# A change to a kernel

A Trainium2 kernel in raw Bass. Each change is traced through the code before it is run; then its result is given, and at the end why.

## The inputs

From the reference program:

~~~python
D_MODEL = 1024
BATCH = 1
SEQ = 512
DEPTH = 2
DEC_BATCH = 8
DEC_SEQ = 4
PAST_LEN = 1024
PAGE_SIZE = 128
M_HEADS = 4
M_HEAD_DIM = D_MODEL // 8
M_WIDTH = M_HEADS * M_HEAD_DIM
CONV_WIDTH = 4
M_CHUNK = 64
A_HEAD_DIM = 64
A_HEADS = (D_MODEL // 2) // A_HEAD_DIM
A_KV_HEADS = A_HEADS // 2
A_GROUP = A_HEADS // A_KV_HEADS
A_WIDTH = A_HEADS * A_HEAD_DIM
A_KV_WIDTH = A_KV_HEADS * A_HEAD_DIM
IDX_HEADS = 8
IDX_DIM = 64
TOPK_MAX = 256
Q_BLOCK = 128
ROPE_THETA = 10000.0
D_FF = ((8 * D_MODEL // 3 + 255) // 256) * 256
NORM_EPS = 1e-6
PROJ_SPLITS = (M_WIDTH, M_WIDTH, M_WIDTH, M_WIDTH, M_HEADS, M_HEADS,
               A_WIDTH, A_KV_WIDTH, A_KV_WIDTH, IDX_HEADS * IDX_DIM, IDX_DIM, IDX_HEADS)
D_IN = sum(PROJ_SPLITS)
MIX_WIDTH = M_WIDTH + A_WIDTH
kernel_name = "hybrid_mlstm_dsa_decoder_step"
_drawn_inputs = setup_inputs
def setup_inputs(seed: int = 0) -> dict:
    key = jax.random.key(seed)
    ks = jax.random.split(key, 24)
    n_pages = PAST_LEN // PAGE_SIZE
    n_used = DEC_BATCH * n_pages
    n_pool = n_used + n_used // 4
    def nrm(k, shape, scale=1.0):
        return scale * jax.random.normal(k, shape, jnp.float32)
    page_table = jax.random.permutation(ks[5], n_pool)[:n_used].reshape(DEC_BATCH, n_pages).astype(jnp.int32)
    b_gate = jnp.concatenate([nrm(ks[13], (DEPTH, M_HEADS), 0.1),
                              3.0 + nrm(ks[14], (DEPTH, M_HEADS), 0.5)], axis=-1)
    return {
        "x_prompt": nrm(ks[0], (BATCH, SEQ, D_MODEL)),
        "x_sample": nrm(ks[1], (DEC_BATCH, DEC_SEQ, D_MODEL)),
        "cache_k": nrm(ks[2], (DEPTH, n_pool, PAGE_SIZE, A_KV_HEADS, A_HEAD_DIM)),
        "cache_v": nrm(ks[3], (DEPTH, n_pool, PAGE_SIZE, A_KV_HEADS, A_HEAD_DIM)),
        "cache_kidx": nrm(ks[4], (DEPTH, n_pool, PAGE_SIZE, IDX_DIM)),
        "page_table": page_table,
        "state_C": nrm(ks[6], (DEPTH, DEC_BATCH, M_HEADS, M_HEAD_DIM, M_HEAD_DIM), 0.1),
        "state_n": nrm(ks[7], (DEPTH, DEC_BATCH, M_HEADS, M_HEAD_DIM), 0.1),
        "state_m": nrm(ks[8], (DEPTH, DEC_BATCH, M_HEADS)),
        "state_conv": nrm(ks[9], (DEPTH, DEC_BATCH, CONV_WIDTH - 1, 2 * M_WIDTH)),
        "g_mix": 1.0 + nrm(ks[10], (DEPTH, D_MODEL), 0.1),
        "w_in": nrm(ks[11], (DEPTH, D_MODEL, D_IN), D_MODEL ** -0.5),
        "conv_w": nrm(ks[12], (DEPTH, CONV_WIDTH, 2 * M_WIDTH), CONV_WIDTH ** -0.5),
        "b_gate": b_gate,
        "g_mout": 1.0 + nrm(ks[15], (DEPTH, M_WIDTH), 0.1),
        "g_q": 1.0 + nrm(ks[16], (DEPTH, A_HEAD_DIM), 0.1),
        "g_k": 1.0 + nrm(ks[17], (DEPTH, A_HEAD_DIM), 0.1),
        "w_out": nrm(ks[18], (DEPTH, MIX_WIDTH, D_MODEL), MIX_WIDTH ** -0.5),
        "g_ffn": 1.0 + nrm(ks[19], (DEPTH, D_MODEL), 0.1),
        "w_gate_up": nrm(ks[20], (DEPTH, D_MODEL, 2 * D_FF), D_MODEL ** -0.5),
        "w_down": nrm(ks[21], (DEPTH, D_FF, D_MODEL), D_FF ** -0.5),
    }
def setup_inputs(seed=0):
    import zlib
    import numpy as np
    out = dict(_drawn_inputs(seed))
    spreads = {}
    factors = {'g_q': 2.869}
    for name, (base, spread) in spreads.items():
        noise = np.random.default_rng([zlib.crc32(name.encode()), seed]).standard_normal(out[name].shape)
        drawn = base * np.exp(spread * noise) if base else spread * noise
        out[name] = __import__('jax').numpy.asarray(drawn.astype(out[name].dtype))
    for name, factor in factors.items():
        out[name] = (out[name] * factor).astype(out[name].dtype)
    return out
~~~

## The kernel

This version passes the check below. Parts that the changes do not touch are left out, as marked.

~~~python
from contextlib import ExitStack
import concourse.bass as bass
from concourse import mybir
F32 = mybir.dt.float32
F32R = mybir.dt.float32r
F16 = mybir.dt.float16
I32 = mybir.dt.int32
ACT = mybir.ActivationFunctionType
ALU = mybir.AluOpType
AX = mybir.AxisListType
P = 128
D = 1024
KT = D // P
SEQ = 512
DB, DT = 8, 4
NS = DB * DT
T = SEQ + NS
HALF = T // 2
# ... lines 19 to 24 left out
MH = 4
KVH, QH, IH, HD = 4, 8, 8, 64
DFF = 2816
FT = DFF // P
EPS = 1e-6
NEG = -1e30
GONE = -3e38
KEYS = PAST + NS
TOPK_P, TOPK_S = 128, 256
QUARTER = PAST // 4
CUT_TESTS = 32
AP_STEPS = 5
HEADS = (0, 2, 1, 3, 4, 6, 5, 7)
CUT_STEPS = (2, 4, 8, 10, 12, 14, 18, 20, 22)
CUT_STATE = len(CUT_STEPS)
CUT_KEYS = CUT_STATE + 9
PICK_STEPS = (3, 7, 13, 17, 23)
# ... lines 42 to 47 stand in the diff
         + [("tok", c, 512) for c in (IQ, AQ, AK, MV, MO)]
         + [("conv", MQ, 512), ("conv", MK, 512)]
         + [("out", 0, 512), ("out", 512, 512)] + [("ffn", 256 * j, 256) for j in range(FT // 2)]
         + [("down", P * j, P) for j in range(KT)])
CONV0 = 1 + 5 * 5
OUT0 = CONV0 + 8
FFN0 = OUT0 + 8
DOWN0 = FFN0 + 2 * FT
SLOTS = {"small": 1, "tok": 5, "conv": 4, "out": 4, "ffn": 4, "down": 1}
EARLY = 3
ROWS_AT, FOLD_AT = 4, (None, 1, 1, 1, 6)
SMALL = [(0, 64, IK), (64, 68, MI), (68, 76, IK + 64), (76, 96, 0), (96, 100, MI + MH)]
ROW_KEY, ROW_IN, ROW_W, ROW_FORGET, NSMALL = 0, 64, 68, 96, 100
# ... lines 61 to 65 left out
CONST = [("ident", P), ("ones", P), ("cos", 160), ("sin", 160), ("bcm", NS), ("blk", DB), ("rep", 2 * P),
         ("sel", MH * P), ("newpen", NS), ("pen0", P)]
# ... lines 68 to 72 left out
def build(nc, A, O):
    ctx = ExitStack()
    with ctx:
# ... lines 76 to 108 left out
        s_sscore = sem("sscore")
# ... lines 110 to 130 left out
        s_conv_silu = sem("conv_silu")
# ... lines 132 to 135 left out
        s_dec_copied = sem("dec_copied")
# ... lines 137 to 154 left out
        s_kicopy = sem("kicopy")
# ... lines 156 to 162 left out
        s_s_dt = sem("s_dt")
# ... lines 164 to 177 left out
        s_pt_copied = sem("pt_copied")
# ... lines 179 to 211 left out
        s_sscore_copied = sem("sscore_copied")
        s_s_small = sem("s_small")
# ... lines 214 to 231 left out
        s_dve_chain = sem("dve_chain")
# ... lines 233 to 238 left out
        x = sb("x", KT * T)
        rawr = sb("rawr", 3 * 576)
# ... lines 241 to 256 left out
        negM = sb("negM", T, MH)
# ... lines 258 to 264 left out
        with ExitStack() as mixing:
            ring, proj, xn, cq, qk2, R4 = (mixing.enter_context(nc.sbuf_tensor(name, [P, cols], F32)) for name, cols in (
                ("ring", 2 * 4096),
                ("proj", 13860),
                ("xn", KT * T),
                ("cq", KT * T),
                ("qk2", KT * T),
                ("R4", 4224)))
        ring_low, h_high, x_high, x_low, w_split_even, w_split_odd = (ctx.enter_context(nc.sbuf_tensor(name, [P, cols], F32R)) for name, cols in (
            ("ring_low", 2 * 4096), ("h_high", 13860), ("x_high", KT * T), ("x_low", KT * T), ("w_split_even", KT * T), ("w_split_odd", 4096)))
        psum = ctx.enter_context(nc.psum_tensor("psum", [P, 8 * 512], F32))
        def ps(bank, n=1):
            return psum[:, 512 * bank:512 * (bank + n)]
        def const(name, rows=P):
            a, n = CAT[name]
            return con[0:rows, a:a + n]
        ident, ones = const("ident"), const("ones")
# ... lines 282 to 286 left out
        sq2v = proj[:, 8720:8720 + KT * T].rearrange("p (k t) -> p k t", k=KT)
        rstd_in, rstd_conv = R4[:, 0:T], x[:, 1024:1024 + T]
        x_spill = nc.dram_tensor("x_spill", (P, KT * T), F32).ap()
# ... lines 290 to 300 left out
        qk = proj[:, 3600:7440].rearrange("p (t h d) -> p t h d", t=5, h=12)
# ... lines 302 to 304 left out
        hid = proj[:, 0:FT * T].rearrange("p (f t) -> p f t", f=FT)
        htok = proj[:, 400:2960].rearrange("p (t h d) -> p t h d", t=5, h=MH)
        kw = xn[:, 0:2560].rearrange("p (t h d) -> p t h d", t=5, h=MH)
        raw = [rawr[:, 576 * (m % 3):576 * (m % 3) + 576] for m in range(8)]
# ... lines 309 to 315 left out
        gr = ([rawr[0:MH, T * r:T * r + T] for r in range(3)]
              + [proj[0:MH, 8720 + T * r:8720 + T * r + T] for r in range(4)])
# ... lines 318 to 320 left out
        rm, ra = pen[0:MH, 0:T], pen[0:MH, T:2 * T]
# ... lines 322 to 342 left out
        sds = small[0:NS, 0:P].rearrange("p (h t) -> p h t", h=MH)
        dec_bc = small[:, 256:288]
# ... lines 345 to 356 left out
        s_pt = [buf.rearrange("p (g c) -> p g c", g=9) for buf in (proj[:, 11824:12976], rawr[:, 0:1152])]
        s_value = (ps(7)[:, 0:256], ps(0)[:, 0:256])
        s_logit = (psum[:, 0:KEYS], psum[:, 3 * 512 - NS:3 * 512 - NS + KEYS])
        small_ss = rawr[:, 1024:1084].rearrange("p (t h) -> p t h", t=5)
# ... lines 361 to 363 left out
        winter = tiny[0:MH, 10:42]
        decT = tiny[0:8, 42:46]
        acol = gcols[:, 0:60].rearrange("p (t q h) -> p t q h", t=5, q=3)
# ... lines 367 to 388 left out
        def sig(f):
            return rawr[:, T * (f % 2):T * (f % 2) + T].rearrange("p (h t) -> p h t", h=2)
# ... lines 391 to 397 left out
        rstd_ffn = pen[:, 0:T]
        hh = h_high[:, 0:FT * T].rearrange("p (f t) -> p f t", f=FT)
        def hid_low(f):
            buf, c = (x_high, T * f) if f < 8 else (x_low, T * (f - 8)) if f < 16 else (w_split_odd, T * (f - 16))
            return buf[:, c:c + T]
# ... lines 403 to 416 left out
        small_slab = rawr[:, 0:KT * NSMALL].rearrange("p (k n) -> p k n", k=KT)
        small_high, small_low = (w_split_odd[:, c:c + KT * NSMALL].rearrange("p (k n) -> p k n", k=KT) for c in (768, 768 + KT * NSMALL))
        small_rows = proj[0:NSMALL, 3600:3600 + T]
# ... lines 420 to 457 left out
        def sync_layer(block, l):
            @block.sync
            def _(sp):
# ... lines 461 to 481 left out
                sp.dma_start(pen[0:MH, 0:2 * T], A["gate_rows"][:, :]).then_inc(s_gate_in, 16)
# ... lines 483 to 515 left out
                sp.dma_start(O["k_p"][lay, 0, :, :, :].rearrange("a (t p) h d -> p (a t) (h d)", p=P), qk[:, 0:4, 8:12, :].rearrange("p t h d -> p t (h d)")).then_inc(s_kv_stored, 16)
                sp.dma_start(O["k_s"][lay, :, :, :, :].rearrange("a b t h d -> (a b t) (h d)"), qk[0:NS, 4, 8:12, :].rearrange("p h d -> p (h d)")).then_inc(s_kv_stored, 16)
# ... lines 518 to 520 left out
                sp.dma_start(negM_rows, negM[:, 0:SEQ]).then_inc(s_negm_bc, 16)
# ... lines 522 to 534 left out
                sp.wait_ge(s_a_s, 4 * QH)
# ... lines 536 to 575 left out
        def pool_layer(block, l):
            @block.gpsimd
            def _(pool):
# ... lines 579 to 665 left out
                pool.wait_ge(s_pv, 4 * QH)
                pool.memset(pen_wide, 0.0)
                pool.memset(kiT[:, :], 0.0).then_inc(s_prepared, 1)
                def mask_keys(h):
                    pool.tensor_tensor(kmask.rearrange("p (b d) -> p b d", b=DB), kw[0:NS, 4, h, :].unsqueeze(1).broadcast_to([NS, DB, P]),
                                       const("blk", NS).unsqueeze(2).broadcast_to([NS, DB, P]), ALU.mult).then_inc(s_kmask_ready, 1)
# ... lines 672 to 674 left out
                pool.wait_ge(s_dec_copied, 1)
                for h in range(MH):
                    pool.tensor_tensor(c0[:, :, h, :], c0[:, :, h, :], dec_bc[:, DB * h:DB * h + DB].unsqueeze(2).broadcast_to([P, DB, P]), ALU.mult)\
# ... lines 678 to 712 left out
        def act_layer(block, l):
            @block.scalar
            def _(act):
                chain = [0]
                def step(ins):
                    chain[0] += 1
                    ins.then_inc(s_act_chain, 1)
                    act.wait_ge(s_act_chain, chain[0])
# ... lines 721 to 745 left out
                def conv_silu(m):
                    act.wait_ge(s_conv_z, m + 1)
                    row, new = conv_row(m), conv_samples(m)
                    act.activation(row[:, 0:SEQ], row[:, 0:SEQ], ACT.Silu)
                    if m < MH:
                        act.wait_ge(s_prepared, 3)
                        act.activation(own_queries(m), new, ACT.Silu)
                    act.activation(row[:, SEQ:T].rearrange("p (b t) -> p b t", b=DB), new, ACT.Silu).then_inc(s_conv_silu, 1)
                def place_history(m):
                    if m == 0:
                        act.wait_ge(s_qk_ready, 1)
                    if m >= 3:
                        act.wait_ge(s_conv_z, m - 2)
# ... lines 759 to 765 stand in the diff
                        act.wait_ge(s_a_max, n + 1)
                        if h == 0 and j >= 2:
# ... lines 768 to 773 stand in the diff
                        act.wait_ge(s_pt_turned, m + 1)
                        if m >= 2:
                            act.wait_ge(s_pv, m - 1)
                        act.activation(a_pt[m % 2][:, 0:w], ps(6)[:, 0:w], ACT.Copy).then_inc(s_pt_copied, 1)
                for k in range(KT):
                    act.wait_ge(s_xn_scaled, k + 1)
                    act.activation(xh[:, k, :], xgv[:, k, :], ACT.Copy).then_inc(s_xn_high, 1)
                    act.activation(sq1v[:, k, :], xv[:, k, :], ACT.Square).then_inc(s_sq1, 1)
                rstd_of(5, s_sum1, s_rstd1, rstd_in.rearrange("p (h t) -> p h t", h=2))
                act.wait_ge(s_rstd_cols, 1)
                act.wait_ge(s_gate_read, 1)
                step(act.activation(gr[2], gr[1], ACT.Abs))
                step(act.activation(gr[2], gr[2], ACT.Exp, scale=-1.0))
                act.activation(gr[2], gr[2], ACT.Ln, bias=1.0).then_inc(s_gate_log, 1)
                token_parts = [[(0, 512, qi[:, :, 0:8, :])],
                               [(256 * a, 256, qk[:, :, 4 * a:4 * a + 4, :].rearrange("p t (c b) d -> p t b c d", c=2)) for a in range(2)],
                               [(0, 256, qk[:, :, 8:12, :]), (256, 256, va)], [(0, 512, mv[:, :, :, 0:P])], [(0, 512, mo)]]
# ... lines 791 to 795 left out
                act.activation(gr[5][:, 0:SEQ], gr[0][:, 0:SEQ], ACT.Exp, bias=negM[:, SEQ - 1:SEQ])
                act.activation(gr[5][:, SEQ:T], gr[5][:, SEQ:T], ACT.Exp)
                act.activation(winter, winter, ACT.Exp).then_inc(s_gate_exps, 1)
# ... lines 799 to 809 left out
                def head_rstd(h0, h1, part):
                    act.wait_ge(s_qk_sums, part)
                    sums = [small_ss[0:rows, t, h0:h1] for rows, t in ((P, slice(0, 4)), (NS, slice(4, 5)))]
                    for v in sums:
                        ins = act.activation(v, v, ACT.Ln, bias=eps[0:v.shape[0], :], scale=1.0 / HD)
                    step(ins)
                    for v in sums:
                        ins = act.activation(v, v, ACT.Exp, scale=-0.5)
                    ins.then_inc(s_qk_rstd, 1)
# ... lines 819 to 823 left out
                head_rstd(0, QH, 1)
# ... lines 825 to 837 left out
                    if n == 19:
                        keep_parts(4)
                def copy_index_keys(b):
                    for hf in range(2):
                        act.wait_ge(s_kiturn, 2 * b + hf + 1)
                        if b >= 2:
                            act.wait_ge(s_sdots, 4 * (b // 2 - 1) + 2 * hf + b % 2 + 1)
                        act.activation(kiTb[:, b % 2, 512 * hf:512 * hf + 512], ps(7)[0:HD, :], ACT.Copy).then_inc(s_kicopy, 1)
                def relu_sample(g):
                    act.wait_ge(s_sdots, 8 * g + 8)
                    if g == 0:
                        act.wait_ge(s_relu_free, 3 * IH)
# ... lines 850 to 858 stand in the diff
                copy_index_keys(5)
                copy_index_keys(6)
                copy_index_keys(7)
                token_tile(4, 4, token_parts[4], ACT.Sigmoid)
                token_slab(4, token_parts[4], ACT.Sigmoid)
                relu_sample(1)
                act.wait_ge(s_snew, 1)
                act.activation(relu_s[:, :, PAST:KEYS], ps(7)[:, 0:64].rearrange("p (g c) -> p g c", g=2), ACT.Relu,
                               scale=HD ** -0.5).then_inc(s_srelu, 1)
                for m in range(3):
                    place_history(m)
                act.wait_ge(s_x_parked, 16)
                for g in range(6):
                    act.wait_ge(s_qt_turned, g + 1)
# ... lines 873 to 882 stand in the diff
                    act.wait_ge(s_c0_turned, g + 1)
# ... lines 884 to 897 stand in the diff
                act.activation(sds.rearrange("p h t -> p (h t)"), sds.rearrange("p h t -> p (h t)"), ACT.Exp).then_inc(s_s_de, 1)
                def head_squares(h, rows, tiles):
                    if rows == P and h >= 2:
                        act.wait_ge(s_head_squared, h - 1)
                    for t in tiles:
                        at = P * (4 * (h % 2) + t if rows == P else 8 + h)
                        ins = act.activation(rawr[0:rows, at:at + P], htok[0:rows, t, h, :], ACT.Square, accum_out=hss[0:rows, t, h:h + 1])
                    ins.then_inc(s_head_squared, 1)
                for n in range(4 * MH):
                    act.wait_ge(s_dtmp_ready, n + 1)
                    d = dtmp[:, n % 2, P * (n % 4):SEQ]
                    act.activation(d, d, ACT.Exp).then_inc(s_dexp, 1)
# ... lines 910 to 928 left out
                def memory_high(h):
                    act.wait_ge(s_mix_turned, h + 1)
                    act.activation(mix_high[:, h, :], ps(2 * (h % 2), 2)[:, 0:T], ACT.Copy).then_inc(s_mix_copied, 1)
# ... lines 932 to 982 left out
        def tensor_layer(block, l):
            @block.tensor
            def _(pe):
# ... lines 986 to 1029 left out
                def conv_tile(m, between=None):
                    n = CONV0 + m
                    high, low = feature_high(m), feature_cols(slab_low(6 + m // 4), m)
                    pe.wait_ge(s_out_free, (tile_unit(4, 1), CONV0)[m] if m < 2 else n - 1)
                    pe.wait_ge(s_w_low, FEAT0 + m + 1)
                    out = ps(2 * (m % 2), 2)
                    for k in range(KT):
                        for q, (w, v) in enumerate(((high, xh), (high, xl), (low, xh))):
                            for hf in range(2):
                                mm = pe.matmul(out[:, 512 * hf:512 * hf + HALF], w[:, k, :], v[:, k, HALF * hf:HALF * hf + HALF],
                                               start=(k == 0 and q == 0), stop=(k == KT - 1 and q == 2))
                        if k == KT - 1:
                            mm.then_inc(s_out_done, 1)
                        if between is not None:
                            between(k)
# ... lines 1045 to 1134 left out
                pe.transpose(ps(7)[0:NS, 60:64], winter, ident[0:MH, 0:MH])
                pe.transpose(ps(7)[0:DB, 64:68], winter.rearrange("p (b t) -> p b t", b=DB)[:, :, 3], ident[0:MH, 0:MH])                  .then_inc(s_small_turned, 1)
# ... lines 1137 to 1173 left out
                def turn_index_keys(b, hf):
                    if hf == 0:
                        pe.wait_ge(ki_in[b], 16 * PAGES)
                    if b >= 1 or hf == 1:
                        pe.wait_ge(s_kicopy, 2 * b + hf)
# ... lines 1179 to 1181 left out
                def index_dots(i, hf):
                    if i == 2 and hf == 0:
                        pe.wait_ge(s_srelu, 1)
                    pe.wait_ge(s_kicopy, 4 * i + 3 + hf)
                    for b in (2 * i, 2 * i + 1):
                        r0 = NS * (b % 4)
                        pe.matmul(ps(5 + hf)[r0:r0 + NS, :], qiTs[:, b, :], kiTb[:, b % 2, 512 * hf:512 * hf + 512],
                                  start=True, stop=True).then_inc(s_sdots, 1)
                fill = ([(3, 6)], [(3, 7)], [(4, 0), (4, 1)], [(4, 2)], [(4, 3)], [(4, 4), (4, 5)], [(4, 6)], [(4, 7)])
                pe.wait_ge(s_relu_done, 3 * IH)
                for b in range(DB):
                    if b % 2 == 0 and b >= 2:
                        index_dots(b // 2 - 1, 0)
                        index_dots(b // 2 - 1, 1)
                    turn_index_keys(b, 0)
                    token_chunk(*fill[b][0], range(0, 2))
                    turn_index_keys(b, 1)
# ... lines 1199 to 1208 stand in the diff
                mm.then_inc(s_snew, 1)
                def turn_pair(g):
                    if g == 0:
                        pe.wait_ge(s_out_free, CONV0)
                        pe.wait_ge(s_qk_ready, 1)
                    if g == 1:
                        pe.wait_ge(s_srelu, 2)
                    if g >= 2:
                        pe.wait_ge(s_qt_copied, g - 1)
                    out = ps(4 + 2 * (g % 2))
                    for t in range(4):
                        cols = slice(P * t, P * t + P)
                        mm = pe.transpose(out[:, cols], qk[:, t, 2 * g:2 * g + 2, :].rearrange("p h d -> p (h d)"), ident)
                    mm.then_inc(s_qt_turned, 1)
                conv_tile(1, lambda k: turn_pair(k) if k < 6 else None)
# ... lines 1224 to 1232 left out
                def add_counts(i, dst):
                    pe.wait_ge(s_sscore_copied, i + 2)
# ... lines 1235 to 1238 left out
                def prompt_step(n):
                    if n == 0:
                        pe.wait_ge(s_sscore_copied, 1)
                    if n < 4 * QH and n % 2 == 0:
# ... lines 1243 to 1246 left out
                        for i in (n, n + 1):
                            j, h = i // QH, HEADS[i % QH]
# ... lines 1249 to 1252 left out
                    if 0 <= m < 4 * QH:
                        j, h = m // QH, HEADS[m % QH]
                        pe.wait_ge(s_pt_copied, m + 1)
# ... lines 1256 to 1262 left out
                    if 0 <= m < 4 * QH:
                        pe.wait_ge(s_a_p, m + 1)
                        if m >= 1:
                            pe.wait_ge(s_pt_copied, m)
                        for s in range(m // QH + 1):
# ... lines 1268 to 1270 left out
                for m in range(2, 8):
                    conv_tile(m, lambda k: prompt_step(AP_STEPS * (m - 2) + after[k]) if k in after else None)
# ... lines 1273 to 1281 left out
                s0 = SEQ
# ... lines 1283 to 1298 left out
                                       start=(b == 0), stop=(b == DB - 1))
                    mm.then_inc(s_cq_done, 1)
                pe.wait_ge(s_c0_in, 16 * DB)
                pe.wait_ge(s_out_free, OUT0 - 1)
                for g in range(9):
                    if g < 8:
                        turn_states(g)
                    if g < 5:
                        prompt_step(AP_REST + g)
                    if g >= 1:
                        state_queries(g - 1)
                    if g >= 4:
                        turn_keys_back(g - 4)
# ... lines 1312 to 1331 stand in the diff
                pe.wait_ge(s_prepared, 1)
                for h in range(MH):
                    mm = pe.matmul(ps(4, 2)[0:NS, 256 * h:256 * h + P + 1], sds[:, h, :], mv[0:NS, 4, h, :], start=True, stop=True)
                mm.then_inc(s_s_num, 1)
                pe.wait_ge(s_s_num_read, 1)
                pe.matmul(ps(5)[0:DB, :], const("blk", NS), kw[0:NS, 4, :, :].rearrange("p h d -> p (h d)"), start=True, stop=True)\
                  .then_inc(s_n_sum, 1)
                def update_memories(h):
                    pe.wait_ge(s_kmask_ready, h + 1)
                    if h >= 1:
                        pe.wait_ge(s_c_new, h)
                    for hf in range(2):
                        mm = pe.matmul(ps(6 + hf), mv[0:NS, 4, h, 0:P], kmask[:, 512 * hf:512 * hf + 512], start=True, stop=True)
# ... lines 1345 to 1374 left out
                for i in range(4):
                    pe.transpose(ps(6)[:, NS * i:NS * i + NS], qk[0:NS, 4, 2 * i:2 * i + 2, :].rearrange("p h d -> p (h d)"), ident[0:NS, 0:NS])
                for p in range(2):
                    mm = pe.transpose(ps(7)[:, NS * p:NS * p + NS], qk[0:NS, 4, 8 + 2 * p:10 + 2 * p, :].rearrange("p h d -> p (h d)"), ident[0:NS, 0:NS])
                mm.then_inc(s_s_turned, 1)
                def turn_out(j):
                    if j >= 2:
                        pe.wait_ge(s_a_copied, j - 1)
                    for f in range(4):
                        mm = pe.transpose(ps(4 + j % 2)[:, P * f:P * f + P], qk[:, j, 2 * f:2 * f + 2, :].rearrange("p h d -> p (h d)"), ident)
# ... lines 1385 to 1404 left out
                def turn_keys(i, hf):
                    for u in range(2):
# ... lines 1407 to 1409 left out
                        for p in range(2):
# ... lines 1411 to 1416 left out
                            if n in CUT_TURNS:
                                add_counts(CUT_KEYS + CUT_TURNS.index(n), ps(7))
# ... lines 1419 to 1496 left out
        def vector_layer(block, l):
            @block.vector
            def _(dve):
                chain = [0]
                def step(ins):
                    chain[0] += 1
                    ins.then_inc(s_dve_chain, 1)
                    dve.wait_ge(s_dve_chain, chain[0])
# ... lines 1505 to 1512 left out
                dve.tensor_tensor(xsv, xv[:, :, SEQ:T], vT[:, 32:32 + KT].unsqueeze(2).broadcast_to([P, KT, NS]), ALU.mult)
# ... lines 1514 to 1524 left out
                dve.tensor_scalar(gr[0], small_rows[ROW_IN:ROW_IN + MH, :], bias_in, None, ALU.add)
                dve.tensor_scalar(gr[1], small_rows[ROW_FORGET:ROW_FORGET + MH, :], bias_forget, None, ALU.add).then_inc(s_gate_read, 1)
# ... lines 1527 to 1533 left out
                dve.tensor_tensor(wx.rearrange("p (b h t) -> p b h t", b=DB, h=IH),
                                  const("rep", NS).rearrange("p (b h t) -> p b h t", b=DB, h=IH),
                                  w_sample.unsqueeze(1).unsqueeze(3).broadcast_to([NS, DB, IH, DT]),
                                  ALU.mult).then_inc(s_w_spread, 1)
                def rope(buf, h0, nh, tmp):
                    for tiles, r in ((slice(0, 4), P), (slice(4, 5), NS)):
                        nt = 4 if r == P else 1
                        a = buf[0:r, tiles, h0:h0 + nh, 0:32]
                        b = buf[0:r, tiles, h0:h0 + nh, 32:64]
                        cos, sin = (const(n, r).rearrange("p (t d) -> p t d", t=5)[:, tiles, :].unsqueeze(2).broadcast_to([r, nt, nh, 32])
                                    for n in ("cos", "sin"))
                        n = nt * nh * 32
                        as_, bs = (tmp[0:r, i * n:(i + 1) * n].rearrange("p (t h d) -> p t h d", t=nt, h=nh) for i in range(2))
                        dve.tensor_tensor(as_, a, sin, ALU.mult)
                        step(dve.tensor_tensor(bs, b, sin, ALU.mult))
                        dve.tensor_tensor(a, a, cos, ALU.mult)
                        step(dve.tensor_tensor(b, b, cos, ALU.mult))
                        dve.tensor_tensor(a, a, bs, ALU.subtract)
                        ins = dve.tensor_tensor(b, b, as_, ALU.add)
                        if r == P:
                            step(ins)
                    return ins
# ... lines 1556 to 1558 left out
                step(dve.tensor_tensor_scan(gr[2], rm, gr[1], 0.0, ALU.mult, ALU.add))
                step(dve.tensor_tensor(gr[0], gr[0], gr[2], ALU.subtract))
                step(dve.tensor_copy(gr[1], gr[0]))
                def seqs(row):
                    return row[:, SEQ:T].rearrange("p (b t) -> p b t", b=DB)
                first = seqs(gr[1])[:, :, 0]
                step(dve.tensor_tensor(first, first, m0T, ALU.max))
                step(dve.tensor_tensor_scan(gr[3], ra, gr[1], 0.0, ALU.add, ALU.max))
                dve.tensor_tensor(gr[6], gr[2], gr[3], ALU.add)
                step(dve.tensor_scalar(negM[:, :], gr[3], -1.0, None, ALU.mult))
                dve.tensor_copy(mrow[:, 0:1], gr[6][:, SEQ - 1:SEQ])
                dve.tensor_copy(mrow[:, 1:9], seqs(gr[6])[:, :, 3])
                dve.tensor_tensor(winter.rearrange("p (b t) -> p b t", b=DB), seqs(negM[:, :]),
                                  m0T.unsqueeze(2).broadcast_to([MH, DB, DT]), ALU.add)
                dve.tensor_tensor(seqs(gr[5]), seqs(gr[0]),
                                  seqs(negM[:, :])[:, :, 3].unsqueeze(2).broadcast_to([MH, DB, DT]), ALU.add).then_inc(s_gate_rows_ready, 1)
# ... lines 1575 to 1577 left out
                step(rope(qi, 0, 9, R4))
# ... lines 1579 to 1583 left out
                dve.tensor_scalar(acol[:, 0:4, 2, :], acol[:, 0:4, 2, :], P ** -0.5, None, ALU.mult)
                dve.tensor_scalar(acol[0:NS, 4, 2, :], acol[0:NS, 4, 2, :], P ** -0.5, None, ALU.mult).then_inc(s_gate_cols_ready, 1)
                def sum_heads(h0, h1, out):
                    nh = h1 - h0
                    dve.wait_ge(s_out_free, out)
                    for t, (_, r) in enumerate(TILES):
                        sq = rawr[0:r, 0:HD * nh].rearrange("p (h d) -> p h d", h=nh)
                        step(dve.tensor_tensor(sq, qk[0:r, t, h0:h1, :], qk[0:r, t, h0:h1, :], ALU.mult))
                        ins = dve.tensor_reduce(small_ss[0:r, t, h0:h1], sq, AX.X, ALU.add)
                        if r == P:
                            step(ins)
                    ins.then_inc(s_qk_sums, 1)
                def scale_heads(h0, h1, part):
                    nh = h1 - h0
                    gain = gqk[:, 0:HD] if h0 == 0 else gqk[:, HD:2 * HD]
                    dve.wait_ge(s_qk_rstd, part)
                    for t, (_, r) in enumerate(TILES):
                        heads = qk[0:r, t, h0:h1, :]
                        step(dve.tensor_tensor(heads, heads, small_ss[0:r, t, h0:h1].unsqueeze(2).broadcast_to([r, nh, HD]), ALU.mult))
                        ins = dve.tensor_tensor(heads, heads, gain[0:r, :].unsqueeze(1).broadcast_to([r, nh, HD]), ALU.mult)
# ... lines 1604 to 1611 stand in the diff
                    step(dve.match_replace(scores, m8, scores, GONE))
                for n in range(3 * IH):
                    j, h = n // IH + 1, n % IH
                    dve.wait_ge(s_relu_done, n + 1)
                    acc = penv[:, j - 1, 0:(j + 1) * P]
                    part = relu_p[:, n % 2, 0:(j + 1) * P]
                    if h == 0:
                        ins = dve.tensor_scalar(acc, part, wP[:, j, h:h + 1], None, ALU.mult)
                    else:
# ... lines 1621 to 1626 stand in the diff
                        pick_round(1)
                def picked(j):
                    scores = penv[:, j - 1, 0:(j + 1) * P]
                    step(dve.tensor_scalar(scores, scores, GONE / 2, NEG, ALU.is_gt, ALU.mult))
                def pick_row(j):
                    dve.wait_ge(s_masked, j)
                    for _ in range(4 if j == 1 else TOPK_P // 8):
                        pick_round(j)
                    picked(j)
                sum_heads(QH, QH + KVH, 1 + 5 * 3)
                pick_row(1)
                scale_heads(QH, QH + KVH, 2)
                step(rope(qk, QH, KVH, rawr))
# ... lines 1640 to 1646 left out
                def count_keys(op, out, column, then=None):
                    ins = dve.tensor_scalar(out[:, :], quart[:, :], cut, 0.0, op, ALU.add, accum_out=counts[:, column:column + 1])
                    if then is not None:
                        ins.then_inc(then, 1)
                def read_sample_scores():
# ... lines 1652 to 1655 left out
                    dve.tensor_tensor(quart[P - NS:P, QUARTER:QUARTER + NS], ps(5)[P - NS:P, 0:NS], new_pen[P - NS:P, :], ALU.add)\
                       .then_inc(s_sscore_copied, 1)
                    dve.wait_ge(s_sscore_copied, 1)
                    count_keys(ALU.is_ge, ranks, 0, s_sscore_copied)
                def test_cut(i, total):
# ... lines 1661 to 1665 left out
                    if i + 1 < CUT_TESTS:
                        count_keys(ALU.is_ge, ranks, 0, s_sscore_copied)
                    else:
                        count_keys(ALU.is_gt, ranks, 0)
                        count_keys(ALU.is_equal, flags, 1, s_sscore_copied)
                def keep_above():
                    dve.wait_ge(s_sscore_copied, CUT_TESTS + 2)
                    dve.tensor_tensor_scan(ranks, ones[:, 0:1].broadcast_to([P, QUARTER + NS]), flags, 0.0, ALU.mult, ALU.add)
                    dve.wait_ge(s_sscore, CUT_TESTS + 2)
                    dve.tensor_scalar(room, ps(7)[:, 511:512], -1.0, float(TOPK_S), ALU.mult, ALU.add).then_inc(s_sscore_copied, 1)
                    dve.wait_ge(s_sscore_copied, CUT_TESTS + 3)
                    step(dve.scalar_tensor_tensor(out=ranks, in0=ranks, scalar=room, in1=flags, op0=ALU.is_le, op1=ALU.mult))
                    step(dve.scalar_tensor_tensor(out=quart[:, :], in0=quart[:, :], scalar=cut, in1=ranks, op0=ALU.is_gt, op1=ALU.add))
# ... lines 1679 to 1683 left out
                def taps(m, js):
                    row, r_ = conv_row(m), raw[m]
                    if js[0] == 0:
# ... lines 1687 to 1692 left out
                        dve.tensor_tensor(hist[:, :, 3:7], out[:, 512 + SEQ - HALF:512 + HALF].rearrange("p (b c) -> p b c", b=DB),
                                          rstd_conv[:, SEQ:T].rearrange("p (b c) -> p b c", b=DB), ALU.mult).then_inc(s_out_free, 1)
                        dve.wait_ge(s_out_free, CONV0 + m + 1)
                    for j in js:
# ... lines 1697 to 1699 left out
                        else:
                            ins = dve.scalar_tensor_tensor(out=row, in0=r_[:, j:j + CONV_ROW], scalar=w, in1=row, op0=ALU.mult, op1=ALU.add)
# ... lines 1702 to 1705 left out
                def prompt_max(n):
                    if n < 4 * QH:
                        j, h = n // QH, n % QH
# ... lines 1709 to 1712 left out
                        mask = const("pen0") if j == 0 else penv[:, j - 1, 0:w]
                        step(dve.tensor_tensor_reduce(a_score[:, n % 3, 0:w], ps(4 + n % 2)[:, 0:w], mask, 1.0, GONE, ALU.add, ALU.max,
# ... lines 1715 to 1717 left out
                def prompt_row(n):
                    m = n + 1 - AP_LAG
                    if m >= QH and m % QH == 0:
                        j = m // QH - 1
                        dve.wait_ge(s_pv, QH * (j + 1))
                        dve.wait_ge(s_a_p, QH * (j + 1))
                        step(dve.reciprocal(a_sum[:, j % 2, :], a_sum[:, j % 2, :]))
                        dve.tensor_tensor(qk[:, j, 0:QH, :], ps(7).rearrange("p (h d) -> p h d", h=QH),
                                          a_sum[:, j % 2, :].unsqueeze(2).broadcast_to([P, QH, HD]), ALU.mult).then_inc(s_a_tok, 1)
# ... lines 1727 to 1730 left out
                for m in range(2, 8):
                    for i in range(AP_STEPS):
                        prompt_max(AP_STEPS * (m - 2) + i)
                        prompt_row(AP_STEPS * (m - 2) + i)
                        if AP_STEPS * (m - 2) + i in CUT_STEPS:
                            test_cut(CUT_STEPS.index(AP_STEPS * (m - 2) + i), ps(4 + (AP_STEPS * (m - 2) + i) % 2))
                        if AP_STEPS * (m - 2) + i in PICK_STEPS:
                            pick_round(3)
                            pick_round(3)
                            if AP_STEPS * (m - 2) + i == PICK_STEPS[-1]:
# ... lines 1741 to 1746 left out
                prompt_max(AP_REST)
                prompt_max(AP_REST + 1)
                test_cut(CUT_STATE, ps(3))
                taps(7, (2, 3))
                for i in range(1, 4):
                    test_cut(CUT_STATE + i, ps(3))
                prompt_row(AP_REST + 4)
                def columns(t, rows, q):
                    return acol[0:rows, t, q, :]
                for t, (_, r) in enumerate(TILES):
                    dve.wait_ge(s_ktok_turned, t + 1)
                    if t == 0:
                        dve.wait_ge(s_out_done, OUT0)
# ... lines 1760 to 1771 stand in the diff
                nqm = R4[0:NS, 0:NS].rearrange("p (h b) -> p h b", h=MH)
                step(dve.tensor_tensor(nqm, ps(7)[0:NS, 0:NS].rearrange("p (h b) -> p h b", h=MH),
                                       const("blk", NS).unsqueeze(1).broadcast_to([NS, MH, DB]), ALU.mult))
                step(dve.tensor_reduce(den[0:NS, 4, :], nqm, AX.X, ALU.add))
                step(dve.tensor_tensor(den[0:NS, 4, :], den[0:NS, 4, :], wi, ALU.mult))
                dve.wait_ge(s_cq_done, 8)
                dve.wait_ge(s_kv_stored, 16 * 6)
                step(dve.tensor_tensor(htok[0:NS, 4, :, :], ps(2)[0:NS, :].rearrange("p (h d) -> p h d", h=MH),
                                       wi.unsqueeze(2).broadcast_to([NS, MH, P]), ALU.mult))
                dve.wait_ge(s_s_num, 1)
                num_s = ps(4, 2)[0:NS, :].rearrange("p (h c) -> p h c", h=MH)
                step(dve.tensor_tensor(den[0:NS, 4, :], den[0:NS, 4, :], num_s[:, :, P], ALU.add))
                dve.tensor_tensor(htok[0:NS, 4, :, :], htok[0:NS, 4, :, :], num_s[:, :, 0:P], ALU.add).then_inc(s_s_num_read, 1)
# ... lines 1785 to 1788 left out
                dve.tensor_tensor(nr, nr, ps(5)[0:DB, :].rearrange("p (h d) -> p h d", h=MH), ALU.add).then_inc(s_n_new, 1)
                def add_memories(h):
                    dve.wait_ge(s_c_decayed, h + 1)
                    dve.wait_ge(s_u_sum, h + 1)
                    dve.tensor_tensor(c0[:, :, h, :], c0[:, :, h, :], ps(6, 2).rearrange("p (b d) -> p b d", b=DB), ALU.add).then_inc(s_c_new, 1)
                def decays(n):
# ... lines 1795 to 1799 left out
                    dve.tensor_scalar(dtmp[:, n % 2, P * s:SEQ], negb[:, h, P * s:SEQ], acol[:, s, 0, h:h + 1], 0.0,
                                      ALU.add, ALU.min).then_inc(s_dtmp_ready, 1)
                def values(h):
# ... lines 1803 to 1807 left out
                    step(dve.tensor_tensor(d, d, acol[:, 0:4, 1, h], ALU.max))
# ... lines 1809 to 1844 left out
                for h in range(QH):
# ... lines 1846 to 1857 left out
                def memory_low(h):
                    dve.wait_ge(s_mix_copied, h + 1)
                    dve.tensor_tensor(mix_low[:, h, :], ps(2 * (h % 2), 2)[:, 0:T], mix_high[:, h, :].bitcast(F32), ALU.subtract).then_inc(s_mix_low, 1)
# ... lines 1861 to 1877 left out
                for i in range(CUT_KEYS, CUT_TESTS):
# ... lines 1879 to 1890 left out
                def sample_part(h):
                    p, src, dst = h // 4, HD * (h // 2 % 2), HD * (h % 2)
                    whole = ps(1)[src:src + HD, :].rearrange("p (g q b c) -> p g q b c", g=2, q=2, b=4)[:, :, p, :, DT * h:DT * h + DT]
                    high, low = (buf[dst:dst + HD, 4 + h // 2, SEQ:T].rearrange("p (g b t) -> p g b t", g=2, b=4) for buf in (mix_high, mix_low))
                    return whole, high, low
                for h in range(QH):
# ... lines 1897 to 1899 left out
                for h in range(QH):
# ... lines 1901 to 1917 left out
                for m in range(KT):
                    v = xv[:, m, :].rearrange("p (h t) -> p h t", h=2)
                    dve.tensor_tensor(v, v, halves(OUT0 + m), ALU.add).then_inc(s_out_free, 1)
# ... lines 1921 to 1951 left out
                def add_down(m):
                    v = xv[:, m, :].rearrange("p (h t) -> p h t", h=2)
                    dve.tensor_tensor(v, v, halves(DOWN0 + m), ALU.add).then_inc(s_out_free, 1)
# ... lines 1955 to 1969 left out
        with nc.Block() as block:
# ... lines 1971 to 1996 left out
            def _(dve):
                dve.memset(eps[:, :], EPS)
                for k in range(KT):
                    dve.wait_ge(s_x_turned, k + 1)
                    dve.tensor_copy(xv[:, k, :], ps(2 * (k % 4), 2)[:, 0:T]).then_inc(s_x_copied, 1)
# ... lines 2002 to 2050 left out
_OUTS = [("y_p", (1, SEQ, D)), ("y_s", (DB, DT, D)),
         ("k_p", (DEPTH, 1, SEQ, KVH, HD)), ("v_p", (DEPTH, 1, SEQ, KVH, HD)), ("kidx_p", (DEPTH, 1, SEQ, HD)),
         ("C_p", (DEPTH, 1, MH, P, P)), ("n_p", (DEPTH, 1, MH, P)), ("m_p", (DEPTH, 1, MH)), ("conv_p", (DEPTH, 1, 3, 1024)),
         ("k_s", (DEPTH, DB, DT, KVH, HD)), ("v_s", (DEPTH, DB, DT, KVH, HD)), ("kidx_s", (DEPTH, DB, DT, HD)),
# ... lines 2055 to 2057 left out
def _constants():
# ... lines 2059 to 2079 left out
    put("sel", (np.arange(MH)[:, None] == np.arange(MH * P)[None, :] // P).astype(np.float32))
    put("pen0", np.where(np.arange(P)[None, :] <= np.arange(P)[:, None], 0.0, NEG))
    rows = np.zeros((MH, 2 * T), np.float32)
    rows[:, 0:T] = 1.0
    rows[:, SEQ:T:DT] = 0.0
    rows[:, T + SEQ::DT] = GONE
    return c, rows
def kernel(**inputs):
# ... lines 2088 to 2092 left out
    for n in ("cache_k", "cache_v"):
        data[n] = data[n].reshape(DEPTH * POOL, PAGE, KVH * HD)
# ... lines 2095 to 2105 left out
~~~

## The check

Each version is built for the chip and then run in the instruction-level simulator with its race detector on. The run must end, and the outputs must be finite and agree with the reference within bounds. A version can fail by a data race, a semaphore race, a deadlock, NaN or inf, wrong values, a read of memory that it has not written, or a refusal by the build. The simulator fills memory that was never written with NaN and refuses most reads of bytes that still belong to an earlier tile.

## Change 1, to the kernel above

~~~diff
--- before.py
+++ after.py
@@ -42,6 +42,7 @@
 CUT_TURNS = (1, 2, 3, 5, 6, 7, 9, 11, 13, 15, 17, 19, 21, 23, 25)
 AP_REST = 6 * AP_STEPS
 AP_LAG = 3
+SILU_STEP = 4 * AP_STEPS
 TILES = [(0, P), (P, P), (2 * P, P), (3 * P, P), (SEQ, NS)]
 MQ, MK, MV, MO, MI, AQ, AK, IQ, IK = 0, 512, 1024, 1536, 2048, 2056, 2568, 3080, 3592
 SLABS = ([("small", 0, 100)]
@@ -759,7 +760,7 @@
                         act.wait_ge(s_conv_done, m - 2)
                     hist = raw[m][:, 3 + SEQ:571].rearrange("p (b c) -> p b c", b=DB)
                     act.activation(hist[:, :, 0:3], convst[:, 24 * m:24 * m + 24].rearrange("p (b j) -> p b j", b=DB), ACT.Copy).then_inc(s_hist, 1)
-                def prompt_probs(n):
+                def prompt_exp(n):
                     if n < 4 * QH:
                         j, h = n // QH, HEADS[n % QH]
                         w = (j + 1) * P
@@ -768,6 +769,7 @@
                             act.wait_ge(s_a_tok, j - 1)
                         act.activation(a_score[:, n % 3, 0:w], a_score[:, n % 3, 0:w], ACT.Exp, bias=a_neg[:, n % 4:n % 4 + 1],
                                        scale=HD ** -0.5, accum_out=a_sum[:, j % 2, h:h + 1]).then_inc(s_a_p, 1)
+                def prompt_copy(n):
                     m = n - (AP_LAG - 1)
                     if 0 <= m < 4 * QH:
                         w = (m // QH + 1) * P
@@ -850,9 +852,9 @@
                     act.activation(relu_s[:, g, 0:PAST], ps(5, 2), ACT.Relu, scale=HD ** -0.5).then_inc(s_srelu, 1)
                 copy_index_keys(0)
                 copy_index_keys(1)
-                head_rstd(QH, QH + KVH, 2)
                 token_slab(3, token_parts[3])
                 copy_index_keys(2)
+                head_rstd(QH, QH + KVH, 2)
                 copy_index_keys(3)
                 copy_index_keys(4)
                 relu_sample(0)
@@ -873,10 +875,16 @@
                     act.activation(qT[:, g, :] if g < 4 else kT2[:, g - 4, :], ps(4 + 2 * (g % 2)), ACT.Copy).then_inc(s_qt_copied, 1)
                 for m in range(2, 8):
                     for n in range(AP_STEPS * (m - 2), AP_STEPS * (m - 1)):
-                        prompt_probs(n)
-                        if n == AP_STEPS * 4:
-                            for i in range(4):
-                                conv_silu(i)
+                        if n != SILU_STEP + 1:
+                            prompt_exp(n)
+                            prompt_copy(n)
+                        else:
+                            conv_silu(0)
+                            conv_silu(1)
+                            prompt_copy(n)
+                            conv_silu(2)
+                            conv_silu(3)
+                            prompt_exp(n)
                     if m < 7:
                         place_history(m + 1)
                 def copy_states(g):
@@ -884,14 +892,13 @@
                     if g >= 2:
                         act.wait_ge(s_cq_done, g - 1)
                     act.activation(ct[:, g % 2, :], ps(g % 2), ACT.Copy).then_inc(s_c0_copied, 1)
-                for g in range(4):
-                    prompt_probs(AP_REST + g)
+                for g in range(8):
+                    if g < 4:
+                        prompt_exp(AP_REST + g)
+                        prompt_copy(AP_REST + g)
                     copy_states(g)
-                copy_states(4)
-                for m in range(4, 8):
-                    conv_silu(m)
-                for g in range(5, 8):
-                    copy_states(g)
+                    for m in ((), (4,), (5, 6), (7,))[g] if g < 4 else ():
+                        conv_silu(m)
                 act.wait_ge(s_tail_turned, 1)
                 act.activation(tail_rows, ps(0, 2)[0:27, :], ACT.Copy).then_inc(s_tail_copied, 1)
                 act.wait_ge(s_s_dt, 1)
@@ -1199,10 +1206,9 @@
                     token_chunk(*fill[b][0], range(2, 4))
                     if len(fill[b]) > 1:
                         token_chunk(*fill[b][1])
-                conv_tile(0)
                 index_dots(3, 0)
                 index_dots(3, 1)
-                pe.wait_ge(s_kicopy, 16)
+                conv_tile(0)
                 for b in range(DB):
                     r0 = NS * (b % 4)
                     mm = pe.matmul(ps(7)[r0:r0 + NS, NS * (b // 4):NS * (b // 4) + NS], qiTs[:, b, :], kiTs, start=True, stop=True)
@@ -1312,20 +1318,22 @@
                     if g == 0:
                         pe.wait_ge(s_out_free, OUT0)
                     add_counts(CUT_STATE + g, ps(3))
+                    if g == 6:
+                        for h in range(MH):
+                            sel = const("sel", MH)[:, P * h:P * h + P]
+                            pe.matmul(ps(3)[0:NS, P + NS * h:P + NS * h + NS], sel[:, 0:NS], negM[:, s0:T], start=True, stop=True)
+                            mm = pe.matmul(ps(3)[:, 2 * P + DB * h:2 * P + DB * h + DB], sel,
+                                           winter.rearrange("p (b t) -> p b t", b=DB)[:, :, 3], start=True, stop=True)
+                        mm.then_inc(s_s_small, 1)
                 pe.wait_ge(s_conv_done, 8)
                 for m in range(8):
                     mm = pe.transpose(ps(0, 2)[0:27, P * m:P * m + P], tails[:, 27 * m:27 * m + 27], ident)
                 mm.then_inc(s_tail_turned, 1)
                 pe.wait_ge(s_a_tok, 4)
-                pe.wait_ge(s_sscore_copied, CUT_KEYS + 2)
                 for h in range(MH):
                     q, k = conv_row(h)[:, s0:T], conv_row(MH + h)[:, s0:T]
                     pe.matmul(ps(7)[0:NS, DB * h:DB * h + DB], q, vT[:, 48 + h:80:MH], start=True, stop=True)
-                    pe.matmul(ps(3)[0:NS, NS * h:NS * h + NS], k, q, start=True, stop=True)
-                    sel = const("sel", MH)[:, P * h:P * h + P]
-                    pe.matmul(ps(3)[0:NS, P + NS * h:P + NS * h + NS], sel[:, 0:NS], negM[:, s0:T], start=True, stop=True)
-                    mm = pe.matmul(ps(3)[:, 2 * P + DB * h:2 * P + DB * h + DB], sel,
-                                   winter.rearrange("p (b t) -> p b t", b=DB)[:, :, 3], start=True, stop=True)
+                    mm = pe.matmul(ps(3)[0:NS, NS * h:NS * h + NS], k, q, start=True, stop=True)
                 mm.then_inc(s_s_small, 1)
                 pe.wait_ge(s_ktok_copied, 5)
                 pe.wait_ge(s_s_sd, 1)
@@ -1604,8 +1612,7 @@
                     step(ins)
                 sum_heads(0, QH, 1 + 5 * 2)
                 scale_heads(0, QH, 1)
-                for h0 in (0, 4):
-                    step(rope(qk, h0, 4, rawr))
+                step(rope(qk, 0, 4, rawr))
                 def pick_round(j):
                     scores = penv[:, j - 1, 0:(j + 1) * P]
                     step(dve.max(m8, scores))
@@ -1621,6 +1628,8 @@
                         ins = dve.scalar_tensor_tensor(out=acc, in0=part, scalar=wP[:, j, h:h + 1], in1=acc, op0=ALU.mult, op1=ALU.add)
                     ins.then_inc(s_relu_free, 1)
                     dve.wait_ge(s_relu_free, n + 1)
+                    if n in (1, 3):
+                        step(rope(qk, 4 + (n - 1), 2, rawr))
                     if n == 12:
                         dve.wait_ge(s_masked, 1)
                     if n >= 12:
@@ -1760,12 +1769,14 @@
                     dve.tensor_tensor(kw[0:r, t, :, :], ps(4 + t % 2)[0:r, :].rearrange("p (h d) -> p h d", h=MH),
                                       columns(t, r, 2).unsqueeze(2).broadcast_to([r, MH, P]), ALU.mult).then_inc(s_ktok_copied, 1)
                     test_cut(CUT_STATE + 4 + t, ps(3))
-                dve.wait_ge(s_s_small, 1)
-                for h in range(MH):
-                    ins = dve.tensor_scalar(sds[:, h, :], ps(3)[0:NS, P + NS * h:P + NS * h + NS], acol[0:NS, 4, 0, h:h + 1], 0.0, ALU.add, ALU.min)
-                ins.then_inc(s_s_dt, 1)
-                dve.tensor_copy(dec_bc, ps(3)[:, 2 * P:2 * P + NS]).then_inc(s_dec_copied, 1)
+                    if t == 3:
+                        dve.wait_ge(s_s_small, 1)
+                        for h in range(MH):
+                            ins = dve.tensor_scalar(sds[:, h, :], ps(3)[0:NS, P + NS * h:P + NS * h + NS], acol[0:NS, 4, 0, h:h + 1], 0.0, ALU.add, ALU.min)
+                        ins.then_inc(s_s_dt, 1)
+                        dve.tensor_copy(dec_bc, ps(3)[:, 2 * P:2 * P + NS]).then_inc(s_dec_copied, 1)
                 dve.wait_ge(s_s_de, 1)
+                dve.wait_ge(s_s_small, 2)
                 step(dve.scalar_tensor_tensor(out=sds, in0=sds, scalar=P ** -0.5, in1=ps(3)[0:NS, 0:P].rearrange("p (h t) -> p h t", h=MH), op0=ALU.mult, op1=ALU.mult))
                 dve.tensor_tensor(sds, sds, const("bcm", NS).unsqueeze(1).broadcast_to([NS, MH, NS]), ALU.mult).then_inc(s_s_sd, 1)
                 wi = gcols[0:NS, 60:64]
~~~

### Trace

1. Hunks in order.
 - H1: `SILU_STEP = 20`.
 - H2/H3: `prompt_probs` is split into `prompt_exp` (s_a_max, s_a_p, a_score) and `prompt_copy` (s_pt_turned, s_pv, ps(6), a_pt).
 - H4: ACT `head_rstd(QH, QH + KVH, 2)` moves behind `copy_index_keys(2)`.
 - H5: at n=21 the order becomes silu 0, 1, copy, silu 2, 3, exp.
 - H6: silu 4..7 are spread over g=1..3 of the `copy_states` loop.
 - H7: PE `conv_tile(0)` moves behind `index_dots(3, *)`, and the wait on s_kicopy 16 goes.
 - H8: PE puts eight `sel` matmuls into ps(3) at g=6 with s_s_small 1. The wait on s_sscore_copied CUT_KEYS+2 goes. The q·k matmuls raise s_s_small to 2.
 - H9: DVE ropes heads 0..3, then 4..5 and 6..7 at n=1 and n=3 of the relu loop (rawr, qk).
 - H10: DVE reads ps(3) for sds and dec_bc inside t=3, and waits s_s_small 2 later.

2. H2/H5: can ACT lock itself by copying before `prompt_exp(21)`? `prompt_copy(21)` has m=19 and waits s_pt_turned 20 and s_pv 18. PE turns m=19 after `pe.wait_ge(s_a_p, m + 1)` = 20, and exp(19) gave that at n=19. PE also waits s_pt_copied 19, which copy m=18 at n=20 gave. DVE would first need exp(21) for score slot 21%3=0, reused at n=24. No cycle is visible. conv_silu(0..3) comes later than before, and s_conv_z 4 was already needed at n=20.

3. H6: is s_conv_z 8 reachable when `conv_silu(7)` runs after g=3? DVE gives the last one in `taps(7, (2, 3))`, behind `prompt_max(31)` and `test_cut(9)`. That test needs PE's `add_counts(9)` at the end of g=0. By its g=3 ACT has done exps 30 and 31, copies m=28..31 and copy_states 0..3, so PE's g=0 has what it needs from ACT. Silu 4..7 still run 4, 5, 6, 7 (the tuple gives `()`, `(4,)`, `(5, 6)`, `(7,)`), so s_conv_silu keeps its meaning. The layout of conv_row is left out. Each call keeps its own wait on s_conv_z m+1.

4. H4: does head_rstd behind `copy_index_keys(2)` make a ring with DVE? copy(2) needs s_kiturn 5 and 6, and s_sdots 1 and 3. PE gets there through `index_dots(0, hf)`, waiting s_kicopy 3 and 4, which copies 0 and 1 gave. DVE stalls in `scale_heads(..., 2)` meanwhile. On the printed PE path up to turn b=2 only DMA, s_kicopy and the token chunks count. The chunks' wait lines are left out; `token_slab(3, ...)` still precedes copy(2) on ACT. Nothing printed closes a ring.

5. H9: are all eight query heads turned, and is the scratch free? n=1 gives h0=4 and n=3 gives h0=6, two heads each, so 4..7 are covered once. Scratch per call is 2·4·2·32 = 512 columns of rawr, below small_ss at 1024. It is DVE's own scratch before the loop too, and `sum_heads(QH, ...)` takes rawr again only after it; `step(...)` waits for the last instruction. PE's `turn_pair` waits s_qk_ready before reading qk; where that is raised is left out.

6. H7: is the removed `pe.wait_ge(s_kicopy, 16)` still implied? `index_dots(3, 1)` waits 4·3+3+1 = 16 on the same queue ahead of the ps(7) matmuls, so ACT's last read of ps(7) is finished. index_dots(3, 0) waits 15. ACT's copy(7) needs s_sdots 10 and 12, from index_dots(2, *) at b=6, not from conv_tile(0). conv_tile(0) touches ps(0, 2) only, and its s_out_done place after the token chunks is kept. Closed.

7. H8, operands: negM and winter are complete long before. Winter was already transposed for s_small_turned, and the shapes are those of the old lines. The outputs lie in ps(3) rows 0..31, columns 128..255, and in all 128 rows, columns 256..287. Each matmul is start and stop at once, so cleared has_written bits lose no partial sum.

8. H8 against DVE: what orders these writes with DVE's reads of bank 3? At g=6 PE runs `add_counts(CUT_STATE + 6, ps(3))`, i=15. It begins with `pe.wait_ge(s_sscore_copied, i + 2)` = 17. DVE's counterpart is `test_cut(CUT_STATE + 4 + t, ps(3))` at t=2, also i=15, which takes its total from ps(3). The body is partly left out, but the operand passed is ps(3) and the counts can only reach DVE there.
 DVE is released by the add_counts result and then reads bank 3. PE meanwhile goes straight into eight matmuls on bank 3, with no wait between. The first wait that would show test 15 has read its total is that of add_counts(16), s_sscore_copied ≥ 18, at g=7, behind the eight matmuls. The dec_bc half covers all 128 partitions, so no quadrant separates the accesses.

9. Might distinct columns excuse it? The Trainium skill's PSUM page says a TensorE write and a VectorE access to one bank and 32-partition quadrant at once collide even at disjoint columns, and that guarding must go by bank × quadrant. The removed line shows the old guard: CUT_KEYS+2 = 20 is reached only by the increment after test 17, so the old matmuls followed every bank-3 total read. Columns do not close this.

10. The other end of H8/H10. At t=3 DVE runs test_cut(16), whose `count_keys(..., s_sscore_copied)` raises the count to 19, then reads ps(3) five times for sds and dec_bc. PE at g=8 runs add_counts(17), which waits for exactly 19 and writes ps(3). Nothing makes it wait for s_dec_copied, so this is a second unordered pair. After the loop the q·k matmuls write ps(3) columns 0..127 without the former wait for 20, while test_cut(17) at t=4 may still read bank 3: a third.

11. s_s_small itself: increments 1 and 2 are both from PE in program order, and DVE waits 1, then 2, before reading columns 0..127. No deadlock: test 16 needs only g=7, and the t=3 wait only g=6.

12. Weighing. Reordered ACT, rope and index work closes on the printed lines as far as they reach. The early bank-3 matmuls do not: directly after the count that releases DVE's read, PE writes the same bank and quadrants. That pair, at g=6 against test_cut(15), is met first; the g=8 and q·k pairs follow. Results might even stay right by value, so an unordered PSUM bank access is the expected report. The remaining doubt is whether disjoint columns in one bank are reported. Forecast: a data race on PSUM bank 3.

Verdict before the run: it fails with a data race (chance of passing: 27 in 100).

### Result

The version failed with a data race.

~~~text
PsumBankConflict: PSUM bank conflict (core 0): DVE READ(psum) and the earlier PE WRITE(psum) both use PSUM bank 3, partitions 0-31, and nothing orders them: the earlier instruction is PE instruction #1521 and engine DVE is only synchronized with PE instructions through #1513.
Prior Instruction I-6704 :  PE Matmult out=[dt.float32@psum_set+1816:[[4096, 128], [1, 8]]] in=[dt.float32@tiny_set+13:[[64, 4], [4, 8]], dt.float32@con_set+1256:[[1544, 4], [1, 128]]] start_tensor_calc=True stop_tensor_calc=True tile_size=(32, 128) tile_position=(0, 0)  update:S[s_small]++1
Current Instruction I-12063 : DVE TensorScalarPtr wait:S[sscore]>=17 out=[dt.int32@small_set+395:[[400, 128], [1, 1]]] in=[dt.float32@psum_set+2047:[[4096, 128], [1, 1]], 256, 65536] op0=AluOpType.is_lt reverse0=False op1=AluOpType.mult reverse1=False apply_transpose=False is_tensor_scalar_addr=False is_scalar_tensor_tensor=False is_tensor_tensor_scan=False negate_second_output=False  update:S[dve_chain]++1
~~~

## Trying a fix

Step 8 found this fault: PE #1521 writes `psum_set+1816`, and DVE's wait `s_sscore` ≥ 17 covers PE only through #1513. The eight matmuls must follow test 14's read and precede `add_counts(15)`; the two pairs of step 10 need `s_dec_copied` and the removed wait for 20.

~~~diff
--- before.py
+++ after.py
@@ -1318,6 +1318,6 @@
                     if g == 0:
                         pe.wait_ge(s_out_free, OUT0)
-                    add_counts(CUT_STATE + g, ps(3))
                     if g == 6:
+                        pe.wait_ge(s_sscore_copied, CUT_STATE + 8)
                         for h in range(MH):
                             sel = const("sel", MH)[:, P * h:P * h + P]
@@ -1326,4 +1326,7 @@
                                            winter.rearrange("p (b t) -> p b t", b=DB)[:, :, 3], start=True, stop=True)
                         mm.then_inc(s_s_small, 1)
+                    if g == 8:
+                        pe.wait_ge(s_dec_copied, 1)
+                    add_counts(CUT_STATE + g, ps(3))
                 pe.wait_ge(s_conv_done, 8)
                 for m in range(8):
@@ -1331,4 +1334,5 @@
                 mm.then_inc(s_tail_turned, 1)
                 pe.wait_ge(s_a_tok, 4)
+                pe.wait_ge(s_sscore_copied, CUT_KEYS + 2)
                 for h in range(MH):
                     q, k = conv_row(h)[:, s0:T], conv_row(MH + h)[:, s0:T]
~~~

Count 17 follows test 14's read, and `add_counts(15)` now carries the eight matmuls into DVE's wait for 17. At g=8 `s_dec_copied` needs only g=6 and g=7, so no ring appears; count 20 needs g=8, already issued. The remaining risk is a fault in left-out lines, such as earlier use of `small` or the moved Silu and rope work, hidden so far. A pass is likelier than not. Chance of passing: 77 in 100.

The patched version passed the check.

The pass bears out the cause; it does not test the three waits apart, and the patched version was not run on a chip. The patch cures the fault. It puts back one removed line, the wait for 20, so the q·k matmuls again follow test 17; the eight `sel` matmuls stay early. "must follow test 14's read and precede `add_counts(15)`" is too narrow: after `add_counts(15)`, a wait for count 18 before the matmuls would also order them against test 15. No other printed place needs mending.

## Why change 1 failed

The rule comes from the message and the Trainium skill's PSUM page: order accesses by bank and quadrant, whatever the columns. Before the change, the products stood after the loop, behind a wait that covered the last test's read of bank 3. That page says hardware raises PSUM_COLLISION and colliding reads mostly return wrong data, so a chip run is exposed whenever the two overlap (not run).

The trace in hindsight. Step 8 decided it, and its inference that DVE takes the total from bank 3 is confirmed. Recounted, step 2 is false where it says that conv_silu(0..3) comes later than before: silu 0 and 1 still follow `prompt_copy(20)` directly, and only silu 2 and 3 move, to behind `prompt_copy(21)`. The forecast does not rest on it. Step 4's "only" passes over `pe.wait_ge(s_relu_done, 3 * IH)`, which is printed ahead of the loop; DVE waits for the same count before `scale_heads(..., 2)`, so no ring follows from it.

Step 12's remaining doubt about disjoint columns is settled: the conflict was reported although the columns differ. Step 10's two further pairs were not reported, since the run ended at the first conflict. The patched version orders both, so its pass does not show that either would have been reported alone.

Steps 3, 4 and 5 rested partly on left-out lines (conv_row, the token chunks' waits, s_qk_ready). The patched version leaves those reorderings unchanged, and it passed the check.

To carry over. When matmuls are moved earlier into a PSUM bank that another engine polls through a handshake, find the wait that proves that engine's last read finished, and issue the matmuls before the next release or wait out the read that it starts as well. Within one quadrant, separate columns do not help.
